# A change to a kernel

A Trainium2 kernel in Tile for eight cores. Each change is traced through the code before it is run; then its result is given, and at the end why.

## The inputs

From the reference program:

~~~python
D_MODEL = 1024
BATCH = 1
SEQ = 256
DEPTH = 1
D_MIX = D_MODEL
D_LRU = D_MIX // 2
N_LRU_BLOCKS = 8
LRU_BLOCK = D_LRU // N_LRU_BLOCKS
CONV_WIDTH = 4
RG_C = 8.0
N_HEADS = 8
HEAD_DIM = (D_MIX - D_LRU) // N_HEADS
D_ATTN = N_HEADS * HEAD_DIM
ROT_DIM = HEAD_DIM // 4
ROPE_THETA = 500000.0
MOBA_BLOCK = 256
MOBA_TOPK = 3
Q_CHUNK = 8
MEM_LEN = 256
N_XHEADS = 4
XHEAD_DIM = D_MODEL // N_XHEADS
N_GROUPS = 4
EXPERTS_PER_GROUP = 8
N_EXPERTS = N_GROUPS * EXPERTS_PER_GROUP
EXPERT_TOPK = 2
D_FF_EXPERT = D_MODEL // 2
MOE_ROWS = 128
D_IN = 2 * D_LRU + 3 * D_ATTN
EPS = 1e-6
kernel_name = 'hymba_rglru_moba_hmoe_block'
~~~

The reference program's inputs, by name, type and shape, before any split over the cores:

~~~text
x: bfloat16 [1, 256, 1024]
mem: bfloat16 [1, 256, 1024]
norm_mix: bfloat16 [1, 1024]
w_in: bfloat16 [1, 1024, 2560]
conv_w: bfloat16 [1, 4, 512]
conv_b: bfloat16 [1, 512]
w_rg: bfloat16 [1, 8, 64, 64]
b_rg: bfloat16 [1, 512]
w_ig: bfloat16 [1, 8, 64, 64]
b_ig: bfloat16 [1, 512]
lru_lambda: bfloat16 [1, 512]
norm_lru_out: bfloat16 [1, 512]
norm_attn_out: bfloat16 [1, 512]
w_out: bfloat16 [1, 1024, 1024]
norm_cross: bfloat16 [1, 1024]
norm_mem: bfloat16 [1, 1024]
w_xq: bfloat16 [1, 1024, 1024]
w_xkv: bfloat16 [1, 1024, 2048]
w_xo: bfloat16 [1, 1024, 1024]
norm_ffn: bfloat16 [1, 1024]
w_router_group: bfloat16 [1, 1024, 4]
b_router_group: bfloat16 [1, 4]
w_router_expert: bfloat16 [1, 1024, 32]
b_router_expert: bfloat16 [1, 32]
w_gate_up: bfloat16 [1, 32, 1024, 1024]
w_down: bfloat16 [1, 32, 512, 1024]
norm_final: bfloat16 [1024]
~~~

## The kernel

This version passes the check below. Parts that the changes do not touch are left out, as marked.

~~~python
import numpy as np
import concourse.bass as bass
from concourse import mybir
from concourse.masks import make_identity
BF = mybir.dt.bfloat16
F16 = mybir.dt.float16
F32 = mybir.dt.float32
AF = mybir.ActivationFunctionType
OP = mybir.AluOpType
AX = mybir.AxisListType
EPS = 1e-6
ALL = ("core_a", "core_b", "hbm")
HEAD = ("core_a", "core_b")
CAP = 32
N0, N1, N2, N3 = 17, 8, 7, 7
def input_shard_spec():
    return {
        "conv_w": (None, None, ALL),
        "conv_b": (None, ALL),
        "w_rg": (None, ALL, None, None),
        "b_rg": (None, ALL),
        "w_ig": (None, ALL, None, None),
# ... lines 23 to 36 left out
    }
def _rope_tables():
    inv = 500000.0 ** (-np.arange(0, 16, 2, dtype=np.float32) / 16)
    ang = np.arange(256, dtype=np.float32)[:, None] * inv[None, :].astype(np.float32)
    c, s = np.cos(ang).T, np.sin(ang).T
    return np.concatenate([np.concatenate([c, c], 0), np.concatenate([-s, s], 0)], 1).astype(np.float32)
def kernel(tc, ins, outs):
    nc = tc.nc
    G8 = [list(range(8))]
    act, ts, tt, stt = nc.scalar.activation, nc.vector.tensor_scalar, nc.vector.tensor_tensor, nc.vector.scalar_tensor_tensor
    def dep(inst, on):
        tc.add_manual_dep(inst.ins, on.ins.name, mybir.DependencyInfo(mybir.DependencyClass.Sync, mybir.DependencyReason.DATA), reason="pace")
    def order(inst, on):
        tc.add_manual_dep(inst.ins, on.ins.name, mybir.DependencyInfo(mybir.DependencyClass.NoSync, mybir.DependencyReason.SCHED_ONLY), reason="order")
    ENG = {mybir.EngineType.PE, mybir.EngineType.Activation, mybir.EngineType.DVE, mybir.EngineType.SP}
    with tc.manual_schedule(engines=ENG), tc.tile_pool(name="sb", bufs=1) as sb, tc.tile_pool(name="psum", bufs=6, space=bass.MemoryType.PSUM) as pp, tc.tile_pool(name="psum2", bufs=2, space=bass.MemoryType.PSUM) as pp2:
        SHARE = {'R3': 't1', 'wk': 't1', 'wv': 't2', 'R5': 't2', 'xs': 't3', 'P6': 't3', 'xh': 't4', 'R6': 't4', 'P6b': 't8', 'R6b': 't1', 'xl': 't5', 'R2': 't5', 'mT': 't6', 'R7': 't6', 'mL': 't7', 'ot': 't7', 'W': 't8', 'P2': 't8', 'rope': 't9', 's1': 't9', 'rc': 't10', 'yb': 't10', 'junk2': 't10', 'junk3': 't9', 'dgx': 't20', 'dgm': 't20', 'Wsw': 't11', 'xsel': 't11', 'xp': 't12', 'hs': 't12', 'hb': 't13', 'r1': 't13', 'hT': 't14', 'r2': 't14', 'O': 't15', 'qT': 't15', 'kT': 't16', 'h2gT': 't16', 'wo': 't17', 'R4': 't17', 'ysq': 't18', 'h1gT': 't18'}
        def T(shape, dt, name):
            return sb.tile(shape, dt, name=name, tag=SHARE.get(name, name))
        def PS(dt=F32):
            return pp.tile([128, 512 if dt == F32 else 1024], dt, tag="ps", name="ps")
        def PK(dt=F32):
            return pp2.tile([128, 512 if dt == F32 else 1024], dt, tag="pk", name="pk")
        class InOrder:
            last = None
            def __getattr__(self, name):
                def call(*a, **k):
                    i = getattr(nc.gpsimd, name)(*a, **k)
                    if InOrder.last is not None:
                        order(i, InOrder.last)
                    InOrder.last = i
                    return i
                return call
        gp = InOrder()
        epst = T([128, 1], F32, "epst")
        nc.vector.memset(epst[:], EPS)
        xs = T([128, 2, 1024], BF, "xs")
        xv = ins["x"][0].rearrange("(h p) d -> p h d", p=128)
# ... lines 75 to 78 left out
        epst2 = T([128, 1], F32, "epst2")
        act(epst2[:], epst[:], AF.Square)
        pid = nc.sync.partition_id()
        onesb = T([128, 512], BF, "onesb")
        nc.vector.memset(onesb[:], 1.0)
        pls = pld = gp.dma_start
        ptt, pts = gp.tensor_tensor, gp.tensor_scalar
        lam = T([64, 1], BF, "lam")
        pls(out=lam[:], in_=ins["lru_lambda"][0].rearrange("(c o) -> c o", o=1))
        def ident(t):
            gp.memset(t[:], 0.0)
            gp.affine_select(out=t[:], in_=t[:], compare_op=OP.not_equal, fill=1.0, base=0, pattern=[[-1, 128]], channel_multiplier=1)
        idb = T([128, 128], BF, "idb")
        ident(idb)
        id32 = T([128, 128], F32, "id32")
        ident(id32)
        nhalf = T([128, 8], F32, "nhalf")
        gp.memset(nhalf[:], -0.5)
        prow = T([8, 128], BF, "prow")
        nc.vector.memset(prow[:], 0.0)
        W = T([128, 8, 320], BF, "W")
        i_w = []
        wj = ins["w_in"][0].rearrange("(p k) (j c) -> p (k j) c", p=128, j=5)
        for k in (0, 2, 4, 6):
            i_w.append(nc.sync.dma_start(out=W[:, k:k + 2].rearrange("p k (j c) -> p (k j) c", j=5), in_=wj[:, 5 * k:5 * k + 10, bass.ds(pid * 64, 64)]))
        wrib = T([64, 128], BF, "wrib")
        pls(out=wrib[:, 0:64], in_=ins["w_rg"][0, 0])
        pls(out=wrib[:, 64:128], in_=ins["w_ig"][0, 0])
        gmm = T([128, 8], BF, "gmm")
        pls(out=prow[6:7, 64:128], in_=ins["b_ig"][0:1, :])
        pls(out=prow[7:8, 0:64], in_=ins["norm_lru_out"][0:1, :])
        pls(out=prow[7:8, 64:128], in_=ins["norm_attn_out"][0:1, :])
        rope = T([128, 512], F32, "rope")
        rt = nc.inline_tensor(_rope_tables(), name="ropetab")
        nc.vector.memset(rope[:, 0:256], 1.0)
        nc.vector.memset(rope[:, 256:512], 0.0)
        nc.sync.dma_start(out=rope[0:16, :], in_=rt[:, :])
        nc.sync.dma_start(out=rope[64:80, :], in_=rt[:, :])
        nc.sync.dma_start(out=prow[0:4, 0:64], in_=ins["conv_w"][0])
        nc.sync.dma_start(out=prow[4:5, 0:64], in_=ins["conv_b"][0:1, :])
        nc.sync.dma_start(out=prow[6:7, 0:64], in_=ins["b_rg"][0:1, :])
        prow2 = T([2, 128], BF, "prow2")
        wr = T([128, 36], BF, "wr")
# ... lines 122 to 124 left out
        mh = pid % 2
        ms = T([128, 2, 1024], BF, "ms")
        wk = T([128, 8, 256], BF, "wk")
        wv = T([128, 8, 256], BF, "wv")
# ... lines 129 to 135 left out
        wxov = ins["w_xo"][0].rearrange("(k p) c -> p k c", p=128)
        bulk = [(ms[:, 0], ins["mem"][0, bass.ds(mh * 128, 128), :]), (ms[:, 1], ins["mem"][0, bass.ds(128 - mh * 128, 128), :])]
        bulk += [(wk[:, k:k + 4], kvv[:, k:k + 4, bass.ds(hd, 256)]) for k in (0, 4)]
        bulk += [(wv[:, k:k + 4], kvv[:, k:k + 4, bass.ds(hd + 1024, 256)]) for k in (0, 4)]
# ... lines 140 to 155 left out
        bulk = iter(bulk)
        def load(n, after=None):
            for j in range(n):
                x = next(bulk, None)
                if x is None:
                    return
                d = nc.sync.dma_start(out=x[0], in_=x[1])
                if after is not None and j == 0:
                    dep(d, after)
                dep(d, prev[-4])
                prev.append(d)
        load(N0)
        ones32 = T([128, 128], F32, "ones32")
        nc.vector.memset(ones32[:], 1.0)
        Wsw = T([128, 8, 128], BF, "Wsw")
        nc.vector.memset(Wsw[:], 0.0)
        xp = T([64, 259], F32, "xp")
        nc.vector.memset(xp[:, 0:3], 0.0)
        P1f = T([128, 264], F32, "P1")
        P1 = P1f[:].bitcast(BF)
        nc.vector.memset(P1f[:, 256:264], 0.0)
        pidv = nc.vector.partition_id()
        def rsqrt(out, ss, n, cols, tmp):
            gp.tensor_scalar(tmp, ss, 1.0 / n, EPS, OP.mult, OP.add)
            gp.tensor_tensor(out, tmp, nhalf[:, 0:cols], OP.pow)
        def warm(n, src, ncol=512):
            w = PK()
            for _ in range(n):
                nc.tensor.matmul(w[:, 0:ncol], onesb[:, 0:128], src, start=True, stop=True)
        warm(5, onesb[:])
        gmix32 = T([128, 8], F32, "gmix32")
        nc.vector.tensor_copy(gmix32[:], gmr[:])
        junk = T([128, 1024], BF, "junk")
        junk2 = T([128, 1024], BF, "junk2")
        ssx = T([128, 4], F32, "ssx")
        rsx = T([128, 2], F32, "rsx")
        e1 = T([64, 12], F32, "e1")
        xh = T([128, 8, 256], BF, "xh")
        xl = T([128, 8, 256], BF, "xl")
        dgx = T([128, 2, 128], F32, "dgx")
        act(junk[:], xs[:, 0], AF.Square, accum_out=ssx[:, 0:1])
        stt(junk2[:], xs[:, 1], 1.0, xs[:, 1], OP.mult, OP.mult, accum_out=ssx[:, 1:2])
        def wswap(k):
            for b in (0, 64):
                gp.tensor_copy(Wsw[:, k, b:b + 8], W[:, k, 128 + b + 8:128 + b + 16])
                gp.tensor_copy(Wsw[:, k, b + 8:b + 16], W[:, k, 128 + b:128 + b + 8])
        rsqrt(rsx[:], ssx[:, 0:2], 1024, 2, ssx[:, 2:4])
        for h in range(2):
            pts(dgx[:, h], id32[:], rsx[:, h:h + 1], None, OP.mult)
        wswap(slice(0, 4))
        pld(out=gmm[:], in_=ins["norm_mem"][0].rearrange("(p k) -> p k", p=128))
        wswap(slice(4, 8))
        def split2(pt, k2, g32, hi, lo):
            for k in (k2, k2 + 1):
                act(hi[:, k], pt[:, 256 * (k - k2):256 * (k - k2) + 256], AF.Copy, scale=g32[:, k:k + 1])
            for k in (k2, k2 + 1):
                stt(lo[:, k], pt[:, 256 * (k - k2):256 * (k - k2) + 256], g32[:, k:k + 1], hi[:, k], OP.mult, OP.subtract)
        def tpose2(src, k2):
            pt = PS(BF)
            for k in range(2):
                for h in range(2):
                    nc.tensor.transpose(pt[:, 256 * k + 128 * h:256 * k + 128 * h + 128], src[:, h].rearrange("p (d k) -> p k d", k=8)[:, k2 + k], idb[:])
            return pt
        xpt = [PS(BF) for _ in range(4)]
        for h in range(2):
            for k in range(8):
                nc.tensor.transpose(xpt[k // 2][:, 256 * (k % 2) + 128 * h:256 * (k % 2) + 128 * h + 128], xs[:, h].rearrange("p (d k) -> p k d", k=8)[:, k], idb[:])
        for k in range(0, 8, 2):
            split2(xpt[k // 2], k, gmix32, xh, xl)
            if k == 0:
                stt(e1[:, 8:9], lam[:], -1.0, lam[:], OP.mult, OP.min)
            if k == 4:
                act(e1[:, 1:2], e1[:, 8:9], AF.Exp)
        p_lru, p_qk, p_sw, p_v = PS(), PS(), PS(), PS()
        bcx, p_pr = PK(), PK(BF)
        def proj1(dst, wt, k):
            for i, a in enumerate((xh, xl)):
                nc.tensor.matmul(dst[:, 0:256], wt, a[:, k], start=(k == 0 and i == 0), stop=(k == 7 and i == 1))
        for k in range(8):
            proj1(p_lru, W[:, k, 0:128], k)
            if k % 2:
                proj1(p_qk, W[:, k // 2, 128:256], k // 2)
            if k == 6:
                nc.tensor.matmul(bcx[:, 0:256], ones32[:], dgx[:].rearrange("p h t -> p (h t)"), start=True, stop=True)
        nc.tensor.transpose(p_pr[:, 0:8], prow[:], idb[0:8, 0:8])
        for k in range(4, 8):
            proj1(p_qk, W[:, k, 128:256], k)
        for k in range(8):
            proj1(p_sw, Wsw[:, k], k)
        rbc = T([128, 256], F32, "rbc")
        act(rbc[:], bcx[:, 0:256], AF.Copy)
        rc = T([128, 512], F32, "rc")
        r1 = T([128, 256], F32, "r1")
        r2 = T([128, 256], F32, "r2")
        ptt(rc[:, 256:512], rope[:, 256:512], rbc[:], OP.mult)
        ptt(rc[:, 0:256], rope[:, 0:256], rbc[:], OP.mult)
        prm = T([128, 8], F32, "prm")
        nc.vector.tensor_copy(prm[:], p_pr[:, 0:8])
        cw32, cb32 = prm[0:64, 0:4], prm[0:64, 4:5]
        gy = prm[:, 7:8]
        bri = T([128, 1], F32, "bri")
        pts(bri[:], prm[:, 6:7], 0.5, None, OP.mult)
        wri = T([64, 128], F32, "wri")
        gp.tensor_copy(wri[:], wrib[:])
        mask = T([128, 3, 128], F32, "mask")
        gp.memset(mask[:], 0.0)
        for j in (0, 2):
            gp.affine_select(out=mask[:, j], in_=mask[:, j], pattern=[[-1, 128]], compare_op=OP.is_ge, fill=-1e30, base=0, channel_multiplier=1)
        tt(xp[:, 3:259], p_lru[0:64, 0:256], rbc[0:64], OP.mult)
        xc = T([64, 256], F32, "xc")
        sp4 = T([64, 2], F32, "sp4")
        qT = T([64, 256], F32, "qT")
        kT = T([64, 256], F32, "kT")
        def conv(j):
            stt(xc[:], xp[:, j:j + 256], cw32[:, j:j + 1], xc[:], OP.mult, OP.add)
        ts(e1[:, 2:3], e1[:, 1:2], 2.0, None, OP.add)
        ts(xc[:], xp[:, 0:256], cw32[:, 0:1], cb32, OP.mult, OP.add)
        nc.vector.reciprocal(e1[:, 2:3], e1[:, 2:3])
        conv(1)
        tt(e1[:, 2:3], e1[:, 2:3], e1[:, 1:2], OP.mult)
        conv(2)
        tt(e1[:, 3:4], e1[:, 2:3], e1[:, 2:3], OP.mult)
        conv(3)
        ts(e1[:, 4:5], e1[:, 3:4], 2.0 / 3, 2.0, OP.mult, OP.add)
        ts(e1[:, 7:8], lam[:], -1.0, 0.0, OP.mult, OP.max)
        ts(e1[:, 3:4], e1[:, 3:4], -0.5, 0.5, OP.mult, OP.add)
        tt(e1[:, 4:5], e1[:, 4:5], e1[:, 2:3], OP.mult)
        act(e1[:, 5:6], e1[:, 4:5], AF.Tanh, scale=0.5)
        tt(r1[:], p_qk[:, 0:256], rc[:, 0:256], OP.mult)
        nc.vector.reciprocal(e1[:, 3:4], e1[:, 3:4])
        tt(e1[:, 6:7], e1[:, 2:3], e1[:, 5:6], OP.subtract)
        tt(r2[:], p_sw[:, 0:256], rc[:, 256:512], OP.mult)
        tt(e1[:, 6:7], e1[:, 6:7], e1[:, 3:4], OP.mult)
        tt(qT[:], r1[0:64], r2[0:64], OP.add)
        tt(e1[:, 4:5], e1[:, 4:5], e1[:, 6:7], OP.add)
        tt(kT[:], r1[64:128], r2[64:128], OP.add)
        tt(e1[:, 4:5], e1[:, 4:5], e1[:, 7:8], OP.add)
        g = T([64, 256], F32, "g")
        ts(sp4[:, 1:2], e1[:, 4:5], -4.0, None, OP.mult)
        ts(sp4[:, 0:1], e1[:, 4:5], 4.0, None, OP.mult)
        tt(g[:], p_lru[64:128, 0:256], rbc[64:128], OP.mult)
        ssm = T([128, 4], F32, "ssm")
        rsm = T([128, 2], F32, "rsm")
        act(junk[:], ms[:, 0], AF.Square, accum_out=ssm[:, 0:1])
        g2 = T([64, 256], F32, "g2")
        ptt(g2[:], g[:], g[:], OP.mult)
        pts(g2[:], g2[:], 0.044715, 1.0, OP.mult, OP.add)
        ptt(g2[:], g2[:], g[:], OP.mult)
        gmem32 = T([128, 8], F32, "gmem32")
        gp.tensor_copy(gmem32[:], gmm[:])
        pld(out=prow2[0:1, :], in_=ins["norm_cross"][0:1, :])
        pld(out=prow2[1:2, :], in_=ins["norm_ffn"][0:1, :])
        pld(out=wr[:, 0:4], in_=ins["w_router_group"][0])
        pld(out=wr[:, 4:36], in_=ins["w_router_expert"][0])
        pld(out=rb[:, 0:4], in_=ins["b_router_group"][0].partition_broadcast(128))
        pld(out=rb[:, 4:36], in_=ins["b_router_expert"][0].partition_broadcast(128))
        pld(out=gfrow[:], in_=ins["norm_ffn"][0].partition_broadcast(128))
        pld(out=gzrow[:], in_=ins["norm_final"][:].partition_broadcast(128))
        p_g, p_s = PS(), PS()
        nc.tensor.matmul(p_g[:, 0:256], wri[:], xc[:], start=True, stop=True)
        for h in range(2):
            for k in range(8):
                for i, a in enumerate((xh, xl)):
                    nc.tensor.matmul(p_v[:, 64 * h:64 * h + 64], a[:, k, 128 * h:128 * h + 128], W[:, k, 256:320], start=(k == 0 and i == 0), stop=(k == 7 and i == 1))
        nc.tensor.matmul(p_s[:, 0:128], qT[:, 0:128], kT[:, 0:128], start=True, stop=True)
        nc.tensor.matmul(p_s[:, 128:384], qT[:, 128:256], kT[:], start=True, stop=True)
        pk = (PK(), PK())
        mpt = [tpose2(ms, k) for k in (0, 2, 4, 6)]
        tr = T([64, 256], F32, "tr")
        ti = T([64, 256], F32, "ti")
        act(tr[:], p_g[0:64, 0:256], AF.Tanh, bias=bri[0:64], scale=0.5)
        act(ti[:], p_g[64:128, 0:256], AF.Tanh, bias=bri[64:128], scale=0.5)
        av = T([64, 256], F32, "av")
        th_ = T([64, 256], F32, "th_")
        act(av[:], tr[:], AF.Exp, bias=sp4[:, 1:2], scale=sp4[:, 1:2])
        act(th_[:], tr[:], AF.Tanh, bias=sp4[:, 0:1], scale=sp4[:, 0:1])
        sm = T([128, 384], F32, "sm")
        mx = T([128, 6], F32, "mx")
        blks = ((0, 128), (128, 384))
        stt(sm[:], p_s[:, 0:384], 0.125, mask[:].rearrange("p a b -> p (a b)"), OP.mult, OP.add)
        for i, (a, b) in enumerate(blks):
            nc.vector.reduce_max(mx[:, i:i + 1], sm[:, a:b], AX.X, negate=True)
            act(sm[:, a:b], sm[:, a:b], AF.Exp, bias=mx[:, i:i + 1], accum_out=mx[:, 2 + i:3 + i])
        act(g2[:], g2[:], AF.Tanh, scale=0.7978845608028654)
        a2 = T([64, 256], F32, "a2")
        tt(a2[:], av[:], av[:], OP.mult)
        stt(a2[:], a2[:], 1.0, th_[:], OP.add, OP.mult)
        act(a2[:], a2[:], AF.Sqrt)
        stt(ti[:], ti[:], 1.0, xc[:], OP.add, OP.mult)
        dg = T([128, 2, 128], F32, "dg")
        nc.vector.reciprocal(mx[:, 4:6], mx[:, 2:4])
        for i in range(2):
            ts(dg[:, i], id32[:], mx[:, 4 + i:5 + i], None, OP.mult)
        v32 = T([128, 2, 64], F32, "v32")
        for h in range(2):
            ts(v32[:, h], p_v[:, 64 * h:64 * h + 64], rsx[:, h:h + 1], None, OP.mult)
        p_t = PS()
        for i in range(3):
            nc.tensor.matmul(p_t[:, 128 * i:128 * i + 128], sm[:, 128 * i:128 * i + 128], dg[:, min(i, 1)], start=True, stop=True)
        pT = T([128, 3, 128], F32, "pT")
        nc.vector.tensor_copy(pT[:].rearrange("p a b -> p (a b)"), p_t[:, 0:384])
        stt(g2[:], g2[:], 1.0, g[:], OP.add, OP.mult)
        p_y = PS()
        pyv = p_y[64:128]
        nc.tensor.matmul(pyv[:, 0:128], v32[:, 0], pT[:, 0], start=True, stop=True)
        nc.tensor.matmul(pyv[:, 128:256], v32[:, 0], pT[:, 1], start=True, stop=False)
        nc.tensor.matmul(pyv[:, 128:256], v32[:, 1], pT[:, 2], start=False, stop=True)
        ysq = T([128, 256], F32, "ysq")
        R1t = T([128, 8 * 264], F32, "R1")
        R1f = R1t[:].rearrange("p (r f) -> p r f", r=8)
        R1 = R1t[:].bitcast(BF).rearrange("p (r f) -> p r f", r=8)
        p_n = p_y[:, 256:260]
        def sumsq(a):
            for j in range(4):
                nc.tensor.matmul(p_n[a:a + 64, j:j + 1], ysq[a:a + 64, 64 * j:64 * j + 64], ones32[a:a + 64, 0:1], start=True, stop=True)
        stt(ti[:], ti[:], 0.5, a2[:], OP.mult, OP.mult)
        hs = T([64, 256], F32, "hs")
        nc.vector.tensor_tensor_scan(hs[:], av[:], ti[:], 0.0, OP.mult, OP.add)
        act(P1[64:128, 0:256], pyv[:, 0:256], AF.Copy, scale=gy[64:128])
        act(ysq[64:128], pyv[:, 0:256], AF.Square)
        Y = T([64, 256], F32, "Y")
        stt(Y[:], hs[:], 0.5, g2[:], OP.mult, OP.mult)
        stt(P1[64:128, 256:512], pyv[:, 0:256], gy[64:128], P1[64:128, 0:256], OP.mult, OP.subtract)
        sumsq(64)
        act(P1f[64:128, 256:260], p_n[64:128, 0:4], AF.Copy)
        ts(P1[0:64, 0:256], Y[:], gy[0:64], None, OP.mult)
        act(ysq[0:64], Y[:], AF.Square)
        stt(P1[0:64, 256:512], Y[:], gy[0:64], P1[0:64, 0:256], OP.mult, OP.subtract)
        sumsq(0)
        i_P1 = act(P1f[0:64, 256:260], p_n[0:64, 0:4], AF.Copy)
        def exchange(dst, src, **pat):
            with tc.collective(replica_groups=G8, shared_outs=[dst[:]], sems=1) as cc:
                (r,) = cc.sems
                inc = cc.remote_dma_broadcast_einops(dst[:], src[:], remote_sem=r, **pat)
                cc.wait_inc(r, inc, acquire=[dst[:]])
        with tc.collective(replica_groups=G8, shared_outs=[R1f[:]], sems=2) as cc:
            ra, rl = cc.sems
            ia = cc.remote_dma_broadcast_einops(R1f[64:128], P1f[64:128], remote_sem=ra, repeat="R p f -> S p R f")
            il = cc.remote_dma_broadcast_einops(R1f[0:64], P1f[0:64], remote_sem=rl, repeat="R p f -> S p R f")
            cc.wait_inc(ra, ia, acquire=[R1f[64:128]])
            cc.wait_inc(rl, il, acquire=[R1f[0:64]])
        load(N1, i_P1)
        mT = T([128, 8, 256], BF, "mT")
        mL = T([128, 8, 256], BF, "mL")
        bcm = p_t
        act(junk[:], ms[:, 1], AF.Square, accum_out=ssm[:, 1:2])
        rsqrt(rsm[:], ssm[:, 0:2], 1024, 2, ssm[:, 2:4])
        dgm = T([128, 2, 128], F32, "dgm")
        for h in range(2):
            pts(dgm[:, h], id32[:], rsm[:, h:h + 1], None, OP.mult)
        kx = T([128, 2, 256], F32, "kx")
        vx = T([128, 2, 128], F16, "vx")
        for k in range(0, 8, 2):
            split2(mpt[k // 2], k, gmem32, mT, mL)
            for kk in (k, k + 1):
                for i, m in enumerate((mT, mL)):
                    for b in range(2):
                        nc.tensor.matmul(pk[b][:, 0:256], wk[:, kk, 128 * b:128 * b + 128], m[:, kk], start=(kk == 0 and i == 0), stop=(kk == 7 and i == 1))
        nc.tensor.matmul(bcm[:, 0:256], ones32[:], dgm[:].rearrange("p h t -> p (h t)"), start=True, stop=True)
        mbc = T([128, 256], F32, "mbc")
        act(mbc[:], bcm[:, 0:256], AF.Copy)
        xown = T([128, 2, 128], BF, "xown")
        nc.vector.tensor_copy(xown[:], xs[:, :, bass.ds(pidv * 128, 128)])
        prm2 = T([128, 2], F32, "prm2")
        nc.tensor.matmul(p_t[:, 256:258], prow2[:], idb[0:2, 0:2], start=True, stop=True)
        nc.vector.tensor_copy(prm2[:], p_t[:, 256:258])
        gc, gf = prm2[:, 0:1], prm2[:, 1:2]
        PV = T([128, 8, 128], F16, "PV")
        VO = T([128, 8, 128], F16, "VO")
        ssy = T([128, 8], F32, "ssy")
        rsy = T([128, 4], F32, "rsy")
        for j, a in ((1, 64), (0, 0)):
            for t in range(2):
                nc.vector.reduce_sum(ssy[64 * t:64 * t + 64, j:j + 3:2], R1f[a:a + 64, :, 256 + t:260:2].rearrange("p r f -> p f r"), AX.X)
        rsqrt(rsy[:], ssy[:, 0:4], 512, 4, ssy[:, 4:8])
        h1 = T([128, 2, 128], F32, "h1")
        ss1 = T([128, 2], F32, "ss1")
# ... lines 433 to 435 left out
        h1gT = T([128, 256], F32, "h1gT")
        pLA = [[PS(), PS()] for h in range(2)]
        for a in (64, 0):
            for h in range(2):
                for R in range(8):
                    for i in range(2):
                        c0 = 256 * i + 128 * h
                        nc.tensor.matmul(pLA[h][a // 64][:, 0:128], R1[a:a + 64, R, c0:c0 + 128], wo[a:a + 64, R, :], start=(R == 0 and i == 0), stop=(R == 7 and i == 1))
        p_h = [PS(), PS()]
        for h in range(2):
            stt(h1[:, h], pLA[h][1][:, 0:128], rsy[:, 2 * h + 1:2 * h + 2], xown[:, h], OP.mult, OP.add)
        for h in range(2):
            stt(h1[:, h], pLA[h][0][:, 0:128], rsy[:, 2 * h:2 * h + 1], h1[:, h], OP.mult, OP.add)
            nc.tensor.transpose(p_h[h][:, 0:128], h1[:, h], id32[:])
        for h in range(2):
            act(junk[:, 0:128], h1[:, h], AF.Square, accum_out=P2f[:, 0, h, 128:129])
            ts(P2[:, 0, h, 0:128], p_h[h][:, 0:128], gc, None, OP.mult)
            stt(P2[:, 0, h, 128:256], p_h[h][:, 0:128], gc, P2[:, 0, h, 0:128], OP.mult, OP.subtract)
            nc.vector.tensor_copy(P2f[:, 1, h], P2f[:, 0, h])
            nc.scalar.copy(P2f[:, 2, h], P2f[:, 0, h])
            i_P2 = gp.tensor_copy(P2f[:, 3, h], P2f[:, 0, h])
        for h in range(2):
            act(h1gT[:, 128 * h:128 * h + 128], p_h[h][:, 0:128], AF.Copy, scale=gf)
        R2t = T([128, 8 * 129], F32, "R2")
        R2f = R2t[:].rearrange("p (r f) -> p r f", r=8)
# ... lines 461 to 463 left out
        load(N2, i_P2)
        act(e1[:, 0:1], e1[:, 1:2], AF.Exp)
        for b in range(2):
            tt(kx[:, b], pk[b][:, 0:256], mbc[:], OP.mult)
        pv = PS()
        for b in range(2):
            for k in range(8):
                for i, m in enumerate((mT, mL)):
                    nc.tensor.matmul(pv[:, 128 * b:128 * b + 128], wv[:, k, 128 * b:128 * b + 128], m[:, k, 0:128], start=(k == 0 and i == 0), stop=(k == 7 and i == 1))
        tt(vx[:], pv[:, 0:256].rearrange("p (b m) -> p b m", b=2), mbc[:, 0:128].unsqueeze(1).to_broadcast([128, 2, 128]), OP.mult)
        for n in range(2):
            po = PS()
            for b in range(2):
                nc.tensor.matmul(po[:], vx[:, b], wxo[:, b, 512 * n:512 * n + 512], start=(b == 0), stop=(b == 1))
            act(PV[:, 4 * n:4 * n + 4].rearrange("p a b -> p (a b)"), po[:], AF.Copy)
        p_q = PS()
        for b in range(2):
            for R in range(8):
                for i in range(2):
                    nc.tensor.matmul(p_q[:, 128 * b:128 * b + 128], wxq[:, R, 128 * b:128 * b + 128], R2[:, R, 128 * i:128 * i + 128], start=(R == 0 and i == 0), stop=(R == 7 and i == 1))
        qx = T([128, 2, 128], F32, "qx")
        ssq = T([128, 6], F32, "ssq")
        nc.vector.reduce_sum(ssq[:, 0:1], R2f[:, :, 128:129].rearrange("p r f -> p f r"), AX.X)
        rsqrt(ssq[:, 2:3], ssq[:, 0:1], 1024, 1, ssq[:, 1:2])
        gp.tensor_scalar(ssq[:, 3:4], ssq[:, 2:3], 1.0 / 16, None, OP.mult)
        exchange(VO, PV, rearrange="R p S f -> S p R f")
        p_x = PS()
        for b in range(2):
            (act(qx[:, b], p_q[:, 128 * b:128 * b + 128], AF.Copy) if b == 0 else nc.vector.tensor_copy(qx[:, b], p_q[:, 128 * b:128 * b + 128]))
        for b in range(2):
            nc.tensor.matmul(p_x[:, 0:256], qx[:, b], kx[:, b], start=(b == 0), stop=(b == 1))
        mxx = T([128, 4], F32, "mxx")
        nc.vector.reduce_max(mxx[:, 0:1], p_x[:, 0:256], AX.X, negate=True)
        tt(mxx[:, 1:2], mxx[:, 0:1], ssq[:, 3:4], OP.mult)
        px = T([128, 256], F16, "px")
        act(px[:], p_x[:, 0:256], AF.Exp, bias=mxx[:, 1:2], scale=ssq[:, 3:4], accum_out=mxx[:, 2:3])
        nc.vector.reciprocal(mxx[:, 3:4], mxx[:, 2:3])
        dgq = T([128, 128], F16, "dgq")
        ts(dgq[:], id32[:], mxx[:, 3:4], None, OP.mult)
        p_p = PS()
        for b in range(2):
            nc.tensor.matmul(p_p[:, 128 * b:128 * b + 128], px[:, 128 * b:128 * b + 128], dgq[:], start=True, stop=True)
        P3 = T([128, 256], F16, "P3")
        i_P3 = act(P3[:], p_p[:, 0:256], AF.Copy)
        R3 = T([128, 8, 256], F16, "R3")
        exchange(R3, P3, repeat="R p f -> S p R f")
        load(N3, i_P3)
        warm(10, onesb[:])
        triu = T([128, 128], BF, "triu")
        gp.affine_select(out=triu[:], in_=onesb[:, 0:128], pattern=[[1, 128]], compare_op=OP.is_gt, fill=0.0, base=0, channel_multiplier=-1)
        iot = T([128, CAP], F32, "iot")
        gp.iota(iot[:], pattern=[[1, CAP]], base=0, channel_multiplier=0, allow_small_or_imprecise_dtypes=True)
        wr32 = T([128, 36], F32, "wr32")
        gp.tensor_copy(wr32[:], wr[:])
        p_2T, p_2N = PS(), PS()
        for tr_, p_2 in ((True, p_2T), (False, p_2N)):
            for th in range(2):
                for hd_ in range(4):
                    for j in range(2):
                        a, b = VO[:, 2 * hd_ + j, :], R3[:, 2 * hd_ + th, 128 * (j ^ th):128 * (j ^ th) + 128]
                        if not tr_:
                            a, b = b, a
                        nc.tensor.matmul(p_2[:, 128 * th:128 * th + 128], a, b, start=(hd_ == 0 and j == 0), stop=(hd_ == 3 and j == 1))
        h2gT = T([128, 256], F32, "h2gT")
        h2 = T([128, 2, 128], F32, "h2")
        h1f, h2f = h1[:].rearrange("p a b -> p (a b)"), h2[:].rearrange("p a b -> p (a b)")
        P4 = T([128, 2, 37], F32, "P4")
        stt(h2gT[:], p_2T[:, 0:256], gf, h1gT[:], OP.mult, OP.add)
        for h in range(2):
            tt(h2[:, h], p_2N[:, 128 * h:128 * h + 128], h1[:, h], OP.add)
        act(junk[:, 0:128], h2[:, 0], AF.Square, accum_out=P4[:, 0, 36:37])
        junk3 = T([128, 128], BF, "junk3")
        stt(junk3[:], h2[:, 1], 1.0, h2[:, 1], OP.mult, OP.mult, accum_out=P4[:, 1, 36:37])
        p_r = PS()
        for h in range(2):
            nc.tensor.matmul(p_r[:, 36 * h:36 * h + 36], h2gT[:, 128 * h:128 * h + 128], wr32[:], start=True, stop=True)
        warm(14, onesb[:])
        i_P4 = act(P4[:, :, 0:36], p_r[:, 0:72].rearrange("p (h e) -> p h e", h=2), AF.Copy)
        R4 = T([128, 8, 74], F32, "R4")
# ... lines 543 to 554 left out
        rs2 = T([128, 2, 2], F32, "rs2")
        gp.tensor_scalar(rs2[:, :, 0:1], lg[:, :, 36:37], 1.0 / 1024, EPS, OP.mult, OP.add)
        gp.tensor_tensor(rs2[:, :, 1:2], rs2[:, :, 0:1], nhalf[:, 0:2].unsqueeze(2), OP.pow)
        L = T([128, 2, 36], F32, "L")
        for h in range(2):
            stt(L[:, h], lg[:, h, 0:36], rs2[:, h, 1:2], rb[:], OP.mult, OP.add)
        gl, el = L[:, :, 0:4], L[:, :, 4:36].rearrange("p h (g e) -> p h g e", g=4)
        bc = lambda ap, n: ap.to_broadcast([128, 2, n])
# ... lines 563 to 572 left out
        nc.vector.reduce_max(rt_[:, :, 0], gl, AX.X)
        tt(ed[:], el, m1[:].unsqueeze(3).to_broadcast([128, 2, 4, 8]), OP.subtract)
        tt(gd[:], gl, bc(rt_[:, :, 0:1], 4), OP.subtract)
        act(ge[:], gd[:], AF.Exp)
        ts(e2[:], ed[:], 0.0, -1e30, OP.is_ge, OP.mult)
        ts(gd[:], gd[:], 0.0, None, OP.is_ge)
        tt(e2[:], e2[:], ed[:], OP.add)
        nc.vector.reduce_sum(rt_[:, :, 1], ge[:], AX.X)
        nc.vector.reduce_max(m2[:], e2[:], AX.X)
        act(w2[:], m2[:], AF.Exp)
        nc.vector.reciprocal(rt_[:, :, 2], rt_[:, :, 1])
        tt(sel[:], ed[:], m2[:].unsqueeze(3).to_broadcast([128, 2, 4, 8]), OP.is_ge)
        act(ed[:], ed[:], AF.Exp)
        ts(w2[:], w2[:], 1.0, None, OP.add)
        tt(sel[:], sel[:], gd[:].unsqueeze(3).to_broadcast([128, 2, 4, 8]), OP.mult)
        nc.vector.reciprocal(w2[:], w2[:])
        Mo = T([128, 2, 4], F32, "Mo")
        Go = T([128, 2, 4], F32, "Go")
# ... lines 591 to 611 left out
        O = T([128, 8, CAP], F32, "O")
        Og = T([128, 8, CAP], BF, "Og")
        Ow = T([128, 2, 128], BF, "Ow")
        GT = T([128, 256], BF, "GT")
# ... lines 616 to 619 left out
        yb = T([128, 1024], BF, "yb")
        def experts(first):
            tt(O[:], iot[:].unsqueeze(1).to_broadcast([128, 8, CAP]), pos[:].rearrange("p h e -> p (h e)").unsqueeze(2).to_broadcast([128, 8, CAP]), OP.is_equal)
            for h in range(2):
# ... lines 624 to 674 left out
        with tc.collective(replica_groups=G8, shared_outs=[R6[:]], sems=1) as cc:
            (r,) = cc.sems
            inc = cc.remote_dma_broadcast_einops(R6[:], P6[:], remote_sem=r, rearrange="R p S h f -> S p R h f")
            cc.wait_inc(r, inc, acquire=[R6[:]])
        def total(R, dst):
            for h in range(2):
                p_f = PS()
                for r in range(8):
                    nc.tensor.matmul(p_f[:, 0:128], idb[:], R[:, r, h], start=(r == 0), stop=(r == 7))
                tt(dst[:, h], p_f[:, 0:128], h2[:, h], OP.add)
# ... lines 685 to 718 left out
~~~

## The check

Each version is built for the chip and then run in the instruction-level simulator with its race detector on. The run must end, and the outputs must be finite and agree with the reference within bounds. A version can fail by a data race, a semaphore race, a deadlock, NaN or inf, wrong values, a read of memory that it has not written, or a refusal by the build. The simulator fills memory that was never written with NaN and refuses most reads of bytes that still belong to an earlier tile. Tile gives a tile its slot at its first write; tiles of one tag take their slots in the order in which the code first writes them, while other ready work may be reordered; a deadlock over slots is found when the kernel is built.

## Change 1, to the kernel above

~~~diff
--- before.py
+++ after.py
@@ -178,6 +178,9 @@
         def rsqrt(out, ss, n, cols, tmp):
             gp.tensor_scalar(tmp, ss, 1.0 / n, EPS, OP.mult, OP.add)
             gp.tensor_tensor(out, tmp, nhalf[:, 0:cols], OP.pow)
+        def warm2(n):
+            for _ in range(n):
+                nc.tensor.matmul(p_s[:], onesb[:, 0:128], onesb[:], start=True, stop=True)
         def warm(n, src, ncol=512):
             w = PK()
             for _ in range(n):
@@ -226,83 +229,91 @@
                 stt(e1[:, 8:9], lam[:], -1.0, lam[:], OP.mult, OP.min)
             if k == 4:
                 act(e1[:, 1:2], e1[:, 8:9], AF.Exp)
-        p_lru, p_qk, p_sw, p_v = PS(), PS(), PS(), PS()
+        p_lru, p_qk, p_sw, p_v, p_g = PS(), PS(), PS(), PS(), PS()
         bcx, p_pr = PK(), PK(BF)
-        def proj1(dst, wt, k):
-            for i, a in enumerate((xh, xl)):
-                nc.tensor.matmul(dst[:, 0:256], wt, a[:, k], start=(k == 0 and i == 0), stop=(k == 7 and i == 1))
+        xhl = (xh, xl)
+        def proj(dst, wt, k, i, first, last):
+            nc.tensor.matmul(dst[:, 0:256], wt, xhl[i][:, k], start=first, stop=last)
         for k in range(8):
-            proj1(p_lru, W[:, k, 0:128], k)
-            if k % 2:
-                proj1(p_qk, W[:, k // 2, 128:256], k // 2)
             if k == 6:
                 nc.tensor.matmul(bcx[:, 0:256], ones32[:], dgx[:].rearrange("p h t -> p (h t)"), start=True, stop=True)
-        nc.tensor.transpose(p_pr[:, 0:8], prow[:], idb[0:8, 0:8])
-        for k in range(4, 8):
-            proj1(p_qk, W[:, k, 128:256], k)
+                nc.tensor.transpose(p_pr[:, 0:8], prow[:], idb[0:8, 0:8])
+            for i in range(2):
+                proj(p_lru, W[:, k, 0:128], k, i, k == 0 and i == 0, k == 7 and i == 1)
+            proj(p_qk, W[:, k, 128:256], k, 0, k == 0, False)
         for k in range(8):
-            proj1(p_sw, Wsw[:, k], k)
+            proj(p_qk, W[:, k, 128:256], k, 1, False, k == 7)
+        wri = T([64, 128], F32, "wri")
+        xc = T([64, 256], F32, "xc")
+        for k in range(8):
+            if k == 6:
+                nc.tensor.matmul(p_g[:, 0:256], wri[:], xc[:], start=True, stop=True)
+            for i in range(2):
+                proj(p_sw, Wsw[:, k], k, i, k == 0 and i == 0, k == 7 and i == 1)
         rbc = T([128, 256], F32, "rbc")
         act(rbc[:], bcx[:, 0:256], AF.Copy)
         rc = T([128, 512], F32, "rc")
         r1 = T([128, 256], F32, "r1")
         r2 = T([128, 256], F32, "r2")
+        gp.tensor_copy(wri[:], wrib[:])
+        ptt(rc[:, 0:256], rope[:, 0:256], rbc[:], OP.mult)
         ptt(rc[:, 256:512], rope[:, 256:512], rbc[:], OP.mult)
-        ptt(rc[:, 0:256], rope[:, 0:256], rbc[:], OP.mult)
+        sp4 = T([64, 2], F32, "sp4")
+        qT = T([64, 256], F32, "qT")
+        kT = T([64, 256], F32, "kT")
+        ts(e1[:, 2:3], e1[:, 1:2], 2.0, None, OP.add)
+        ts(e1[:, 7:8], lam[:], -1.0, 0.0, OP.mult, OP.max)
+        nc.vector.reciprocal(e1[:, 2:3], e1[:, 2:3])
+        tt(e1[:, 2:3], e1[:, 2:3], e1[:, 1:2], OP.mult)
+        tt(e1[:, 3:4], e1[:, 2:3], e1[:, 2:3], OP.mult)
+        ts(e1[:, 4:5], e1[:, 3:4], 2.0 / 3, 2.0, OP.mult, OP.add)
+        ts(e1[:, 3:4], e1[:, 3:4], -0.5, 0.5, OP.mult, OP.add)
+        tt(e1[:, 4:5], e1[:, 4:5], e1[:, 2:3], OP.mult)
+        act(e1[:, 5:6], e1[:, 4:5], AF.Tanh, scale=0.5)
         prm = T([128, 8], F32, "prm")
         nc.vector.tensor_copy(prm[:], p_pr[:, 0:8])
         cw32, cb32 = prm[0:64, 0:4], prm[0:64, 4:5]
         gy = prm[:, 7:8]
+        tt(xp[:, 3:259], p_lru[0:64, 0:256], rbc[0:64], OP.mult)
         bri = T([128, 1], F32, "bri")
         pts(bri[:], prm[:, 6:7], 0.5, None, OP.mult)
-        wri = T([64, 128], F32, "wri")
-        gp.tensor_copy(wri[:], wrib[:])
+        def conv(j):
+            stt(xc[:], xp[:, j:j + 256], cw32[:, j:j + 1], xc[:], OP.mult, OP.add)
+        nc.vector.reciprocal(e1[:, 3:4], e1[:, 3:4])
+        ts(xc[:], xp[:, 0:256], cw32[:, 0:1], cb32, OP.mult, OP.add)
+        tt(e1[:, 6:7], e1[:, 2:3], e1[:, 5:6], OP.subtract)
+        conv(1)
+        tt(e1[:, 6:7], e1[:, 6:7], e1[:, 3:4], OP.mult)
+        conv(2)
+        tt(e1[:, 4:5], e1[:, 4:5], e1[:, 6:7], OP.add)
+        conv(3)
+        tt(e1[:, 4:5], e1[:, 4:5], e1[:, 7:8], OP.add)
+        g = T([64, 256], F32, "g")
+        tt(g[:], p_lru[64:128, 0:256], rbc[64:128], OP.mult)
+        ts(sp4[:, 1:2], e1[:, 4:5], -4.0, None, OP.mult)
+        ts(sp4[:, 0:1], e1[:, 4:5], 4.0, None, OP.mult)
+        tt(r1[:], p_qk[:, 0:256], rc[:, 0:256], OP.mult)
+        tt(r2[:], p_sw[:, 0:256], rc[:, 256:512], OP.mult)
+        tt(qT[:], r1[0:64], r2[0:64], OP.add)
+        tt(kT[:], r1[64:128], r2[64:128], OP.add)
+        ssm = T([128, 4], F32, "ssm")
+        rsm = T([128, 2], F32, "rsm")
+        for h in range(2):
+            act(junk[:], ms[:, h], AF.Square, accum_out=ssm[:, h:h + 1])
+        g2 = T([64, 256], F32, "g2")
+        ptt(g2[:], g[:], g[:], OP.mult)
+        pts(g2[:], g2[:], 0.044715, 1.0, OP.mult, OP.add)
+        ptt(g2[:], g2[:], g[:], OP.mult)
         mask = T([128, 3, 128], F32, "mask")
         gp.memset(mask[:], 0.0)
         for j in (0, 2):
             gp.affine_select(out=mask[:, j], in_=mask[:, j], pattern=[[-1, 128]], compare_op=OP.is_ge, fill=-1e30, base=0, channel_multiplier=1)
-        tt(xp[:, 3:259], p_lru[0:64, 0:256], rbc[0:64], OP.mult)
-        xc = T([64, 256], F32, "xc")
-        sp4 = T([64, 2], F32, "sp4")
-        qT = T([64, 256], F32, "qT")
-        kT = T([64, 256], F32, "kT")
-        def conv(j):
-            stt(xc[:], xp[:, j:j + 256], cw32[:, j:j + 1], xc[:], OP.mult, OP.add)
-        ts(e1[:, 2:3], e1[:, 1:2], 2.0, None, OP.add)
-        ts(xc[:], xp[:, 0:256], cw32[:, 0:1], cb32, OP.mult, OP.add)
-        nc.vector.reciprocal(e1[:, 2:3], e1[:, 2:3])
-        conv(1)
-        tt(e1[:, 2:3], e1[:, 2:3], e1[:, 1:2], OP.mult)
-        conv(2)
-        tt(e1[:, 3:4], e1[:, 2:3], e1[:, 2:3], OP.mult)
-        conv(3)
-        ts(e1[:, 4:5], e1[:, 3:4], 2.0 / 3, 2.0, OP.mult, OP.add)
-        ts(e1[:, 7:8], lam[:], -1.0, 0.0, OP.mult, OP.max)
-        ts(e1[:, 3:4], e1[:, 3:4], -0.5, 0.5, OP.mult, OP.add)
-        tt(e1[:, 4:5], e1[:, 4:5], e1[:, 2:3], OP.mult)
-        act(e1[:, 5:6], e1[:, 4:5], AF.Tanh, scale=0.5)
-        tt(r1[:], p_qk[:, 0:256], rc[:, 0:256], OP.mult)
-        nc.vector.reciprocal(e1[:, 3:4], e1[:, 3:4])
-        tt(e1[:, 6:7], e1[:, 2:3], e1[:, 5:6], OP.subtract)
-        tt(r2[:], p_sw[:, 0:256], rc[:, 256:512], OP.mult)
-        tt(e1[:, 6:7], e1[:, 6:7], e1[:, 3:4], OP.mult)
-        tt(qT[:], r1[0:64], r2[0:64], OP.add)
-        tt(e1[:, 4:5], e1[:, 4:5], e1[:, 6:7], OP.add)
-        tt(kT[:], r1[64:128], r2[64:128], OP.add)
-        tt(e1[:, 4:5], e1[:, 4:5], e1[:, 7:8], OP.add)
-        g = T([64, 256], F32, "g")
-        ts(sp4[:, 1:2], e1[:, 4:5], -4.0, None, OP.mult)
-        ts(sp4[:, 0:1], e1[:, 4:5], 4.0, None, OP.mult)
-        tt(g[:], p_lru[64:128, 0:256], rbc[64:128], OP.mult)
-        ssm = T([128, 4], F32, "ssm")
-        rsm = T([128, 2], F32, "rsm")
-        act(junk[:], ms[:, 0], AF.Square, accum_out=ssm[:, 0:1])
-        g2 = T([64, 256], F32, "g2")
-        ptt(g2[:], g[:], g[:], OP.mult)
-        pts(g2[:], g2[:], 0.044715, 1.0, OP.mult, OP.add)
-        ptt(g2[:], g2[:], g[:], OP.mult)
         gmem32 = T([128, 8], F32, "gmem32")
         gp.tensor_copy(gmem32[:], gmm[:])
+        rsqrt(rsm[:], ssm[:, 0:2], 1024, 2, ssm[:, 2:4])
+        dgm = T([128, 2, 128], F32, "dgm")
+        for h in range(2):
+            pts(dgm[:, h], id32[:], rsm[:, h:h + 1], None, OP.mult)
         pld(out=prow2[0:1, :], in_=ins["norm_cross"][0:1, :])
         pld(out=prow2[1:2, :], in_=ins["norm_ffn"][0:1, :])
         pld(out=wr[:, 0:4], in_=ins["w_router_group"][0])
@@ -311,14 +322,13 @@
         pld(out=rb[:, 4:36], in_=ins["b_router_expert"][0].partition_broadcast(128))
         pld(out=gfrow[:], in_=ins["norm_ffn"][0].partition_broadcast(128))
         pld(out=gzrow[:], in_=ins["norm_final"][:].partition_broadcast(128))
-        p_g, p_s = PS(), PS()
-        nc.tensor.matmul(p_g[:, 0:256], wri[:], xc[:], start=True, stop=True)
+        p_s = PS()
+        nc.tensor.matmul(p_s[:, 0:128], qT[:, 0:128], kT[:, 0:128], start=True, stop=True)
+        nc.tensor.matmul(p_s[:, 128:384], qT[:, 128:256], kT[:], start=True, stop=True)
         for h in range(2):
             for k in range(8):
                 for i, a in enumerate((xh, xl)):
                     nc.tensor.matmul(p_v[:, 64 * h:64 * h + 64], a[:, k, 128 * h:128 * h + 128], W[:, k, 256:320], start=(k == 0 and i == 0), stop=(k == 7 and i == 1))
-        nc.tensor.matmul(p_s[:, 0:128], qT[:, 0:128], kT[:, 0:128], start=True, stop=True)
-        nc.tensor.matmul(p_s[:, 128:384], qT[:, 128:256], kT[:], start=True, stop=True)
         pk = (PK(), PK())
         mpt = [tpose2(ms, k) for k in (0, 2, 4, 6)]
         tr = T([64, 256], F32, "tr")
@@ -329,32 +339,37 @@
         th_ = T([64, 256], F32, "th_")
         act(av[:], tr[:], AF.Exp, bias=sp4[:, 1:2], scale=sp4[:, 1:2])
         act(th_[:], tr[:], AF.Tanh, bias=sp4[:, 0:1], scale=sp4[:, 0:1])
+        act(g2[:], g2[:], AF.Tanh, scale=0.7978845608028654)
+        act(e1[:, 9:10], epst[0:64], AF.Ln)
         sm = T([128, 384], F32, "sm")
         mx = T([128, 6], F32, "mx")
+        dg = T([128, 2, 128], F32, "dg")
+        a2 = T([64, 256], F32, "a2")
+        v32 = T([128, 2, 64], F32, "v32")
         blks = ((0, 128), (128, 384))
         stt(sm[:], p_s[:, 0:384], 0.125, mask[:].rearrange("p a b -> p (a b)"), OP.mult, OP.add)
         for i, (a, b) in enumerate(blks):
             nc.vector.reduce_max(mx[:, i:i + 1], sm[:, a:b], AX.X, negate=True)
             act(sm[:, a:b], sm[:, a:b], AF.Exp, bias=mx[:, i:i + 1], accum_out=mx[:, 2 + i:3 + i])
-        act(g2[:], g2[:], AF.Tanh, scale=0.7978845608028654)
-        a2 = T([64, 256], F32, "a2")
         tt(a2[:], av[:], av[:], OP.mult)
         stt(a2[:], a2[:], 1.0, th_[:], OP.add, OP.mult)
-        act(a2[:], a2[:], AF.Sqrt)
+        act(a2[:], a2[:], AF.Ln)
+        act(a2[:], a2[:], AF.Exp, scale=0.5)
+        for i in range(2):
+            nc.vector.reciprocal(mx[:, 4 + i:5 + i], mx[:, 2 + i:3 + i])
+            ts(dg[:, i], id32[:], mx[:, 4 + i:5 + i], None, OP.mult)
         stt(ti[:], ti[:], 1.0, xc[:], OP.add, OP.mult)
-        dg = T([128, 2, 128], F32, "dg")
-        nc.vector.reciprocal(mx[:, 4:6], mx[:, 2:4])
-        for i in range(2):
-            ts(dg[:, i], id32[:], mx[:, 4 + i:5 + i], None, OP.mult)
-        v32 = T([128, 2, 64], F32, "v32")
         for h in range(2):
             ts(v32[:, h], p_v[:, 64 * h:64 * h + 64], rsx[:, h:h + 1], None, OP.mult)
+        stt(g2[:], g2[:], 1.0, g[:], OP.add, OP.mult)
         p_t = PS()
         for i in range(3):
             nc.tensor.matmul(p_t[:, 128 * i:128 * i + 128], sm[:, 128 * i:128 * i + 128], dg[:, min(i, 1)], start=True, stop=True)
         pT = T([128, 3, 128], F32, "pT")
+        hs = T([64, 256], F32, "hs")
+        stt(ti[:], ti[:], 0.5, a2[:], OP.mult, OP.mult)
         nc.vector.tensor_copy(pT[:].rearrange("p a b -> p (a b)"), p_t[:, 0:384])
-        stt(g2[:], g2[:], 1.0, g[:], OP.add, OP.mult)
+        nc.vector.tensor_tensor_scan(hs[:], av[:], ti[:], 0.0, OP.mult, OP.add)
         p_y = PS()
         pyv = p_y[64:128]
         nc.tensor.matmul(pyv[:, 0:128], v32[:, 0], pT[:, 0], start=True, stop=True)
@@ -368,9 +383,6 @@
         def sumsq(a):
             for j in range(4):
                 nc.tensor.matmul(p_n[a:a + 64, j:j + 1], ysq[a:a + 64, 64 * j:64 * j + 64], ones32[a:a + 64, 0:1], start=True, stop=True)
-        stt(ti[:], ti[:], 0.5, a2[:], OP.mult, OP.mult)
-        hs = T([64, 256], F32, "hs")
-        nc.vector.tensor_tensor_scan(hs[:], av[:], ti[:], 0.0, OP.mult, OP.add)
         act(P1[64:128, 0:256], pyv[:, 0:256], AF.Copy, scale=gy[64:128])
         act(ysq[64:128], pyv[:, 0:256], AF.Square)
         Y = T([64, 256], F32, "Y")
@@ -398,11 +410,6 @@
         mT = T([128, 8, 256], BF, "mT")
         mL = T([128, 8, 256], BF, "mL")
         bcm = p_t
-        act(junk[:], ms[:, 1], AF.Square, accum_out=ssm[:, 1:2])
-        rsqrt(rsm[:], ssm[:, 0:2], 1024, 2, ssm[:, 2:4])
-        dgm = T([128, 2, 128], F32, "dgm")
-        for h in range(2):
-            pts(dgm[:, h], id32[:], rsm[:, h:h + 1], None, OP.mult)
         kx = T([128, 2, 256], F32, "kx")
         vx = T([128, 2, 128], F16, "vx")
         for k in range(0, 8, 2):
~~~

### Trace

1. Hunks, in order.
 - `warm2(n)` is added: matmuls into `p_s`.
 - The projections are rewritten. `p_g` joins the PS group (tag ps, 6 slots). `proj1` becomes `proj`, and the p_qk hi and lo terms go in separate passes. The `p_pr` transpose moves to k == 6. `wri` and `xc` are created early, and the `p_g` matmul moves to k == 6 of the p_sw loop.
 - Vector and GpSimd work is reordered: the `wri` copy, rc, the e1 chain, the convolution, r1/r2, g, mask, both `ms` squares, `rsm` and `dgm` (tag t20).
 - The `p_s` matmuls move ahead of `p_v`; the old `p_g` matmul goes.
 - Sqrt of `a2` becomes Ln then Exp. An Ln of `epst` goes into `e1[:, 9:10]`. The reciprocal is split, and v32, g2, ti and hs (t12) move.
 - The old places of hs and of rsm/dgm are deleted.

2. `warm2`: is it called, and does `p_s` exist by then? No printed line calls it, and the body is evaluated only on a call. It emits nothing here.

3. Accumulation flags. For p_lru, k=0, i=0 has start true and k=7, i=1 has stop true; 16 products, same set as before. For p_qk, the first pass covers i=0 for k=0..7 with start at k=0, and the second covers i=1 with stop at k=7; again 16. p_lru and p_qk are separate tiles, one bank each, so the clearing of has_written bits over a whole bank, which the Trainium skill describes under PSUM, does not cross between them. `bcx` and `p_pr` are separate PK tiles. This hunk keeps its sums.

4. PS slots in first-write order: xpt 0..3 take four, p_lru the fifth, p_qk the sixth. p_sw then needs an xpt release, and p_g the next. The split2 calls read the xpt tiles without needing any later PE result, so they free. p_s and p_v take the other two xpt slots. The four mpt tiles need p_lru, p_qk, p_sw and p_g released. Their readers are the xp, g, r1 and r2 instructions on Vector and tr and ti on Scalar, none of which needs mpt. p_t then takes p_s's slot after `stt(sm...)`, and p_y takes p_v's after v32, whose lines precede p_t. No slot cycle.

5. Who writes the operands of the moved matmul before it reads them? The new text is:
`wri = T([64, 128], F32, "wri")`, `xc = T([64, 256], F32, "xc")`, then in the loop `if k == 6: nc.tensor.matmul(p_g[:, 0:256], wri[:], xc[:], start=True, stop=True)`.
`T` only calls `sb.tile`; it writes nothing. Trips k=0..5 issue p_sw products only. Trip 6 issues the read of `wri` and `xc`. Only after the loop comes `gp.tensor_copy(wri[:], wrib[:])`, and later still `ts(xc[:], xp[:, 0:256], ...)` and conv(1) to conv(3).

6. Could dependency tracking make that read wait for the later writes? Dependencies are recorded per instruction through the tile's access history. When the matmul is traced, the history of `wri` and `xc` holds no write, so no read-after-write edge can arise. The later copy and `ts` are recorded as writes following a read, so they would be ordered behind the matmul. Source order sets the meaning here, although the intent was clearly a runtime wait on conv(3).

7. Could older data lie under the same names? Neither `wri` nor `xc` appears in SHARE, so each has its own tag with one buffer, and no earlier printed line writes either. A slot is given at the first write, which comes later than this read. In the old version the wri copy and all four convolution steps preceded the p_g matmul, and that old matmul is deleted, so no later one refills p_g with correct values. The read meets bytes never written.

8. What would follow if the run continued? Unwritten memory is NaN, so p_g, then tr, ti and av would be NaN. That comes after the read itself. A build that insisted on a slot for the reader could alternatively find the matmul waiting for a tile whose first write waits for the matmul; the printed lines do not settle that behaviour.

9. Vector chain: `tt(e1[:, 6:7], ..., e1[:, 5:6])` needs the Scalar Tanh, which follows rbc and needs `e1[:, 4:5]`, written earlier on Vector. rbc needs bcx, issued at k == 6 of the first loop. No cycle. xp is complete before `ts(xc...)`, since columns 0:3 are zeroed and 3:259 written by the moved `tt`.

10. t20 and t12: dgm's first write waits for dgx's last reader, the bcx matmul, already issued; hs's first write waits for xp's last reader, conv(3), earlier on Vector. Both close. Both halves of ssm are written by the looped squares before `rsqrt(rsm...)`.

11. Ln of a2: `th_` is the Tanh of sp4·(tr + 1), with sp4 positive and tr not below -1, so a2 is nonnegative. An exact zero would give minus infinity, but that needs a saturated gate; it is possible rather than shown. `act(e1[:, 9:10], epst[0:64], AF.Ln)` takes 1e-6 and its result has no printed reader.

12. Mask now follows g2 on the GpSimd queue and still precedes `stt(sm...)` in the source; g needs only p_lru and rbc. No loop arises.

13. Weighing: the fault of steps 5 to 7 is met on every schedule, since the read precedes any write in traced order. The zero in step 11 is only possible and comes later. The forecast is a failure by a read of never-written `wri` and `xc`, with a build-time deadlock as the less likely form.

Verdict before the run: it reads memory that it has not written, or goes out of bounds (chance of passing: 4 in 100).

### Result

The version read memory that it had not written, or went out of bounds.

~~~text
concourse.bass_interp.WorkerFailure: Worker process crashed during simulation: 1 (exit code 1), 2 (exit code 1), 3 (exit code 1), 4 (exit code 1), 5 (exit code 1), 6 (exit code 1), 7 (exit code 1), 8 (exit code 1)
Worker 1 raised RuntimeError: Attempt to read data for sbuf tensor wri_310 (id: 52) accessed memory that's uninitialized
(The other workers' errors are in this exception's `raised`, and on stderr.)
~~~

## Trying a fix

Steps 5 to 7 found this fault: the uninitialized tensor `wri_310` is `wri`, read by the early `p_g` matmul. `xc` has the same slip. The repair must trace that read after both writers and keep `p_g` inside the `p_sw` loop, so the loop moves behind `conv(3)`.

~~~diff
--- before.py
+++ after.py
@@ -246,9 +246,4 @@
         wri = T([64, 128], F32, "wri")
         xc = T([64, 256], F32, "xc")
-        for k in range(8):
-            if k == 6:
-                nc.tensor.matmul(p_g[:, 0:256], wri[:], xc[:], start=True, stop=True)
-            for i in range(2):
-                proj(p_sw, Wsw[:, k], k, i, k == 0 and i == 0, k == 7 and i == 1)
         rbc = T([128, 256], F32, "rbc")
         act(rbc[:], bcx[:, 0:256], AF.Copy)
@@ -288,4 +283,9 @@
         tt(e1[:, 4:5], e1[:, 4:5], e1[:, 6:7], OP.add)
         conv(3)
+        for k in range(8):
+            if k == 6:
+                nc.tensor.matmul(p_g[:, 0:256], wri[:], xc[:], start=True, stop=True)
+            for i in range(2):
+                proj(p_sw, Wsw[:, k], k, i, k == 0 and i == 0, k == 7 and i == 1)
         tt(e1[:, 4:5], e1[:, 4:5], e1[:, 7:8], OP.add)
         g = T([64, 256], F32, "g")
~~~

The `p_g` matmul now follows the `wri` copy and `conv(3)` in the code, so it waits for both. No TensorE line stands between the old and new places, so the order of matmuls and of first writes under tag ps stays. `conv(3)` needs `p_lru`, `rbc` and `prm`, never `p_sw`; `r2` still follows the loop. A cycle seems excluded. What remains is a hidden fault, such as Ln of a zero in `a2`, which is unlikely. Chance of passing: 88 in 100.

The patched version passed the check.

The pass confirms that both operands of the `p_g` matmul are now written before it reads them, and that no hidden fault stopped the run; the patched version was not run on a chip. The patch cures the fault. It gives up nothing of the change: `p_g` still stands at `k == 6` between `p_sw` products. Moving only the matmul and the trips from `k == 6` behind `conv(3)` would also do.

## Why change 1 failed

The deciding rule comes from the code model: Tile derives dependencies from the accesses traced so far, so a read traced before any write gets no edge from that write. Before the change, the copy into `wri` and all four convolution steps stood ahead of the only `p_g` matmul, which protected it.

A chip would be harmed, by the code: with no edge to the producers, the gate matmul would multiply whatever the two buffers held, and nothing printed recomputes `p_g` (not run).

The trace in hindsight. The forecast was right. Step 5 decided it by following the trips and finding the copy and the convolution after the loop; steps 6 and 7 closed the two escapes, a later edge and older data.

Step 1 mislabels one item: it lists both `ms` squares under Vector and GpSimd work, while `act` is `nc.scalar.activation`, so they run on Scalar. Nothing in the forecast rests on it. The counts that decide steps 3 and 4 hold: 16 products each for `p_lru` and `p_qk`, and four xpt slots plus those two fill the six of tag ps.

The result settles the doubt of step 8: the simulator was reached and refused the read, so neither a slot deadlock nor NaN came first. Step 11's zero in `a2` stays possible in principle; the patched version keeps the Ln lines and passed.

To carry over. When a change moves an instruction earlier in the source, as here a matmul, check that the lines writing each operand still stand before it in the source; creating the tile early with `T(...)` supplies no data and no dependency.
